# A change to a kernel

A Trainium2 kernel in raw Bass. Each change is traced through the code before it is run; then its result is given, and at the end why.

## The inputs

From the reference program:

~~~python
D_MODEL = 1024
BATCH = 1
SEQ = 256
DEPTH = 2
HEAD_DIM = 64
ROPE_THETA = 500000.0
ROT_DIM = HEAD_DIM // 4
GRID_W = 64
EPS = 1e-6
NEG_INF = -1e30
QBLK = 128
A_HEADS = 3 * D_MODEL // (4 * HEAD_DIM)
A_WIDTH = A_HEADS * HEAD_DIM
A_PATTERNS = ((128, 1), (512, 4), (2048, 16))
B_GROUP_DIM = 64
B_GROUPS = D_MODEL // (4 * B_GROUP_DIM)
B_WIDTH = B_GROUPS * B_GROUP_DIM
B_CHUNK = 128
EVEN_IN = 3 * A_WIDTH + 2 * B_WIDTH
C_HEADS = D_MODEL // (2 * HEAD_DIM)
C_Q_RANK = D_MODEL // 4
C_KV_RANK = D_MODEL // 8
C_NOPE = HEAD_DIM
C_ROPE = HEAD_DIM // 2
C_V = HEAD_DIM
D_HEADS = D_MODEL // (2 * HEAD_DIM)
D_KV_HEADS = 2
D_GROUP = D_HEADS // D_KV_HEADS
D_THETA = 10000.0
ODD_IN = C_Q_RANK + C_KV_RANK + C_ROPE + (D_HEADS + 2 * D_KV_HEADS) * HEAD_DIM
N_EXPERTS = 16
EC_FACTOR = 2
EXPERT_FF = 512
N_Q_HEADS = 8
N_KV_HEADS = 2
GROUP = N_Q_HEADS // N_KV_HEADS
WINDOW = 128
ATTN_BLOCK = WINDOW
Q_WIDTH = N_Q_HEADS * HEAD_DIM
KV_WIDTH = N_KV_HEADS * HEAD_DIM
def setup_inputs(seed=0):
    out = dict(first_inputs(seed))
    for name, value in second_inputs(seed + 1).items():
        if name != "x":
            out[name + "_2"] = value
    return out
def setup_inputs(seed=0):
    import zlib
    import numpy as np
    out = dict(_drawn_inputs(seed))
    spreads = {}
    factors = {'even_gmlp_norm': 2.966,
     'even_b_spatial': 2.881,
     'odd_cq_norm': 8.0,
     'odd_ckv_norm': 8.0,
     'odd_dq_norm': 8.0,
     'odd_dk_norm': 8.0,
     'norm_ffn1_2': 4.677,
     'norm_mix_2': 3.495,
     'norm_ffn2_2': 5.541,
     'attn_sinks_2': 18.126,
     'conv_ln_g_2': 22.343,
     'conv_ln_b_2': 23.126,
     'gate_a_b_2': 51.319,
     'gate_x_b_2': 33.801,
     'norm_final_2': 22.141,
     'conv_b_b_2': 8.0,
     'lru_conv_b_2': 4.944,
     'rel_bias_2': 3.226}
    for name, (base, spread) in spreads.items():
        noise = np.random.default_rng([zlib.crc32(name.encode()), seed]).standard_normal(out[name].shape)
        drawn = base * np.exp(spread * noise) if base else spread * noise
        out[name] = jnp.asarray(drawn.astype(out[name].dtype))
    for name, factor in factors.items():
        out[name] = (out[name] * factor).astype(out[name].dtype)
    return out
~~~

## The kernel

This version passes the check below. Parts that the changes do not touch are left out, as marked.

~~~python
from contextlib import ExitStack
import concourse.bass as bass
import numpy as np
from concourse import mybir
F32 = mybir.dt.float32
F32R = mybir.dt.float32r
ACT = mybir.ActivationFunctionType
ALU = mybir.AluOpType
AX = mybir.AxisListType
P = 128
T = 256
NT = T // P
D = 1024
KD = D // P
SLOT = 4096
RING = 6
EPS, LN_EPS = 1e-6, 1e-5
OFF = -1e30
E, CAP = 16, 32
GRP = P // CAP
FF = 2816
# ... lines 22 to 25 left out
HD = 64
A_HEADS, C_HEADS, G_HEADS, S_HEADS = 12, 8, 8, 8
C_DIM = 96
KW = 31
# ... lines 30 to 33 left out
START, N_SLOTS = {}, 0
for _name, _n in STAGES:
# ... lines 36 to 42 stand in the diff
def columns(parts):
    at, out = 0, {}
# ... lines 45 to 48 left out
PCOL, NPARAM = columns(PARAMS)
CCOL, NCONST = columns(CONSTS)
SPAN = 512
def build(nc, stream, params, consts, buckets, final_rows, x_in, out):
    ctx = ExitStack()
    with ctx:
        def sb(name, shape, dt=F32):
            return ctx.enter_context(nc.sbuf_tensor(name, shape, dt))
        def sem(name):
            return ctx.enter_context(nc.semaphore(name))
# ... lines 59 to 65 left out
        cat = sb("cat", [P, NT, D])
# ... lines 67 to 70 left out
        stat = sb("stat", [P, 256])
        ones = sb("ones", [E, T])
        bank = [ctx.enter_context(nc.psum_tensor(f"bank{i}", [P, 512], F32)) for i in range(8)]
        spread = nc.dram_tensor("spread", [8, SPAN], F32)
        def pc(name):
            return par[:, PCOL[name][0]:PCOL[name][1]]
        def cc(name):
            return con[:, CCOL[name][0]:CCOL[name][1]]
        ident, flip = cc("ident"), cc("flip")
        gains = pc("gains").rearrange("p (n k) -> p n k", k=KD)
        W = work
        def region(at, shape):
            n = int(np.prod(shape))
            ap = W[:, at:at + n]
            if len(shape) == 2:
                return ap.rearrange("p (a b) -> p a b", a=shape[0])
            if len(shape) == 3:
                return ap.rearrange("p (a b c) -> p a b c", a=shape[0], b=shape[1])
            return ap
        def part(name, base, at, shape):
            return nc.alloc_sbuf_tensor_at(name, [P] + shape, F32R, offset=base + 4 * at)
        hT_hi = part("hT_hi", hT_base, 0, [KD, T])
        norm_lo, cat_lo = part("norm_lo", cat_base, 0, [KD, T]), part("cat_lo", xn_base, 0, [KD, T])
        act_hi, act_lo = part("act_hi", work_base, 3072, [2, T]), part("act_lo", work_base, 3584, [2, T])
# ... lines 95 to 102 stand in the diff
        slot_in = [sem(f"slot_in{i}") for i in range(RING)]
        slot_used = [sem(f"slot_used{i}") for i in range(RING)]
# ... lines 105 to 111 left out
        turned = sem("turned")
        turn_out = [sem("turn_out_act"), sem("turn_out_dve")]
        turn_src = sem("turn_src")
# ... lines 115 to 120 left out
        scores_done = sem("scores_done")
        masked_done = sem("masked_done")
        probs_done = sem("probs_done")
# ... lines 124 to 130 stand in the diff
        expert_silu = sem("expert_silu")
        expert_act = sem("expert_act")
# ... lines 133 to 154 left out
        bias_out = sem("bias_out")
# ... lines 156 to 165 left out
        rec_hi, rec_lo = sem("rec_hi"), sem("rec_lo")
        final_in = sem("final_in")
        stored = sem("stored")
        def ge(eng, s, v):
            if v > 0:
                eng.wait_ge(s, v)
        def slot(n):
            return ring[:, n % RING, :]
        def loaded(eng, n):
            eng.wait_ge(slot_in[n % RING], 16 * (n // RING + 1))
        def used(eng, n):
            eng.wait_ge(slot_used[n % RING], n // RING + 1)
# ... lines 178 to 180 left out
        def step(eng, ins):
            ins.then_inc(dve_step, 1)
            dve_steps[0] += 1
            eng.wait_ge(dve_step, dve_steps[0])
        def norm_groups(q):
            groups = []
            for b in range(4):
                pieces = [(xn[:, t, (2 * b + kk) * P:(2 * b + kk + 1) * P], kk * T + t * P, P, P)
                          for kk in range(2) for t in range(NT)]
                outs = [(hT[:, 2 * b + kk, :], (P, kk * T, T), gains[:, q, 2 * b + kk:2 * b + kk + 1])
# ... lines 191 to 199 stand in the diff
            return groups
        def pair_groups(blocks):
            groups = []
# ... lines 203 to 209 left out
        uA = region(0, (NT, FF))
        qkA = region(5632, (12, T))
        A_GROUPS = pair_groups([(lambda t, b=b: uA[:, t, b * P:(b + 1) * P], P, qkA[:, b, :]) for b in range(12)])
# ... lines 213 to 223 left out
        C1_GROUPS = [
            ([(uC[:, t, k * P:(k + 1) * P], k * T + t * P, P, P) for k in range(2) for t in range(NT)],
             [(cT[:, k, :], (P, k * T, T), cg[:, k:k + 1]) for k in range(2)]),
            ([(uC[:, t, 256:384], t * P, P, P) for t in range(NT)], [(cT[:, 2, :], (P, 0, T), cg[:, 2:3])]),
        ]
        C2_GROUPS = pair_groups(
            [(lambda t, h=h: upq[:, t, h * C_DIM:(h + 1) * C_DIM], C_DIM, qcT[0:C_DIM, h, :]) for h in range(C_HEADS)]
            + [(lambda t, h=h: kc[:, t, h, :], C_DIM, kcT[0:C_DIM, h, :]) for h in range(C_HEADS)])
        C3_GROUPS = pair_groups(
            [(lambda t, b=b: uC[:, t, 512 + b * P:640 + b * P], P, dT[:, b, :]) for b in range(4)]
            + [(lambda t, b=b: dkk[:, t, 2 * b:2 * b + 2, :].rearrange("p a b -> p (a b)"), P, dT[:, 4 + b, :])
               for b in range(2)])
# ... lines 236 to 240 left out
        bias_s = region(4728, (S_HEADS, 2 * T))
# ... lines 242 to 246 left out
        S1_GROUPS = pair_groups([(lambda t, b=b: uS[:, t, b * P:(b + 1) * P], P, qkS[:, b, :]) for b in range(4)]
                                + [(lambda t, b=b: dkk[:, t, 2 * b:2 * b + 2, :].rearrange("p a b -> p (a b)"), P,
                                    qkS[:, 4 + b, :]) for b in range(2)])
# ... lines 250 to 272 left out
        top8 = W[0:E, 11296:11304]
        posT = region(11304, (NT, E))
# ... lines 275 to 288 stand in the diff
                signal = turn_lo if name in SPLIT_TURNS else turn_out[g % 2]
                totals[signal.name] = totals.get(signal.name, 0) + 1
                TURN_DONE.append((signal, totals[signal.name]))
        def turn_pe(pe, name, lo=0, hi=None):
            first, end = TURN_AT[name]
            for g in range(first + lo, end if hi is None else first + hi):
                if g >= 4:
                    pe.wait_ge(*TURN_DONE[g - 4])
                for src, at, rows, cols in TURNS[g][0]:
                    last = nc.tensor.transpose(bank[g % 4][0:rows, at:at + cols], src, ident)
                last.then_inc(turned, 1)
        def turn_evac(eng, which, name):
            for g in range(*TURN_AT[name]):
                if g % 2 != which:
                    continue
                eng.wait_ge(turned, g + 1)
                for dst, (rows, at, n), gain in TURNS[g][1]:
                    src = bank[g % 4][0:rows, at:at + n]
                    if which == 0:
                        last = nc.scalar.activation(dst, src, ACT.Copy, scale=1.0 if gain is None else gain)
                    elif gain is None:
                        last = nc.vector.tensor_copy(dst, src)
# ... lines 311 to 318 stand in the diff
                eng.wait_ge(turn_hi, TURN_DONE[g][1])
            low = cat_lo if name.startswith("cat") else norm_lo
            for kk in range(2):
                k = 2 * j + kk
                src, high = bank[g % 4][:, kk * T:(kk + 1) * T], hT_hi[:, k, :]
                gain = None if name.startswith("cat") else gains[:, int(name[1:]), k:k + 1]
                if which == 0:
                    last = nc.scalar.activation(high, src, ACT.Copy, scale=1.0 if gain is None else gain)
                elif gain is None:
                    last = nc.vector.tensor_tensor(low[:, k, :], src, high.bitcast(F32), ALU.subtract)
                else:
                    last = nc.vector.scalar_tensor_tensor(low[:, k, :], src, gain, high.bitcast(F32), ALU.mult,
                                                          ALU.subtract)
            last.then_inc(turn_lo if which else turn_hi, 1)
        def turns_out(eng, name):
            first, end = TURN_AT[name]
            for g in range(max(first, end - 2), end):
                eng.wait_ge(*TURN_DONE[g])
# ... lines 337 to 362 left out
        def split_high(act, name, u, it=0):
# ... lines 364 to 368 left out
            nc.scalar.activation(high_buf(name, u), raw_unit(name, u), ACT.Copy).then_inc(hi_done, 1)
# ... lines 370 to 377 left out
        def low_ready(pe, name, u, it=0):
            n = START[name] + u // 4
            if slot_end(name, u):
                pe.wait_ge(slot_used[n % RING], n // RING + 1 + it)
            else:
# ... lines 383 to 388 stand in the diff
        def up(n, tiles, first, base, stride, width, last):
            return (n, tiles, lambda k: slot(n)[:, base + k * stride:base + k * stride + width],
                    lambda k, t: cT[:, first + k, t * P:(t + 1) * P], width, last)
# ... lines 392 to 408 left out
        def split_stage(m):
            for name in SPLIT_PROJ:
                first, end = PROJ_AT[name]
# ... lines 412 to 420 left out
        def proj_pe(pe, name):
            for m in range(*PROJ_AT[name]):
                n, tiles, rhs, lhs, width, last_use = PROJ[m]
                loaded(pe, n)
                for t in range(NT):
# ... lines 426 to 432 left out
                    else:
# ... lines 434 to 440 stand in the diff
                for t in range(NT):
                    if m >= 2:
                        ge(pe, proj_free[t], freed(m - 2, t))
                if m in LAST_ADDS and name in TAILS:
                    for t in range(NT):
                        for j in range(4):
# ... lines 447 to 451 left out
                            for kk in range(2):
                                for left, right in ((hT_hi, high), (left_lo, high), (hT_hi, low)):
                                    mm = nc.tensor.matmul(proj_bank(m, t)[:, 0:width],
# ... lines 455 to 457 left out
                                                          skip_group_check=True)
# ... lines 459 to 462 left out
                    continue
                for j in range(4):
                    u = 4 * (m - first) + j
# ... lines 466 to 472 stand in the diff
                            for left in (hT_hi, left_lo):
                                nc.tensor.matmul(proj_bank(m, t)[:, 0:width], left[:, 2 * j + kk, t * P:(t + 1) * P],
                                                 high[:, kk, 0:width], start=(j == 0 and kk == 0 and left is hT_hi),
                                                 stop=False, skip_group_check=True)
                    low_ready(pe, name, u)
                    for kk in range(2):
                        for t in range(NT):
                            mm = nc.tensor.matmul(proj_bank(m, t)[:, 0:width], hT_hi[:, 2 * j + kk, t * P:(t + 1) * P],
                                                  low[:, kk, 0:width], start=False, stop=(j == 3 and kk == 1),
                                                  skip_group_check=True)
                    mm.then_inc(unit_used, 1)
        def split_proj(eng, which, name, dst=None, midway=None):
            first, end = PROJ_AT[name]
            part_of = split_low if which else split_high
# ... lines 487 to 493 stand in the diff
                if m + 1 < end:
# ... lines 495 to 498 left out
        def proj_out(eng, m, t):
            if split_stage(m):
                name, c = split_stage(m)
                eng.wait_ge(unit_used, UNIT_BASE[name] + 4 * c + 4)
            elif t == 1 and PROJ[m][5]:
                used(eng, PROJ[m][0])
            else:
                eng.wait_ge(proj_done[t], sum(1 for i in range(m + 1)
                                              if not (t == 1 and PROJ[i][5]) and split_stage(i) is None))
        def proj_copy_one(eng, m, t, dst):
            proj_out(eng, m, t)
            src = proj_bank(m, t)[:, 0:PROJ[m][4]]
            if t == 0:
                nc.scalar.activation(dst, src, ACT.Copy).then_inc(proj_free[t], 1)
            else:
                nc.vector.tensor_copy(dst, src).then_inc(proj_free[t], 1)
        def proj_copy(eng, name, t, dst):
            first, end = PROJ_AT[name]
            for m in range(first, end):
                proj_copy_one(eng, m, t, dst(m - first))
        def projected(eng, name):
            m = PROJ_AT[name][1] - 1
            eng.wait_ge(proj_free[0], freed(m, 0))
            eng.wait_ge(proj_free[1], freed(m, 1))
        def residual_add(v, name):
            first, end = PROJ_AT[name]
            for m in range(first, end):
                for t in range(NT):
                    early = m == end - 1 and t == 0 and name in TAILS
                    if early:
                        v.wait_ge(tail_done, TAILS.index(name) + 1)
# ... lines 530 to 543 left out
        SS, MS, RS = 64, 66, 68
        STAGE_AFTER = {"n2": "c_in", "n4": "ffn0", "n6": "ffn1", "n7": "ffn2", "n9": "ffn3"}
        EARLY = 2
        def norm_act(act, p, name=None):
# ... lines 548 to 554 left out
            if name is not None:
                act.wait_ge(power_out, POWERS[name] + 1)
                nc.scalar.activation(xn[:, 0, :], x[:, 0, :], ACT.Copy, scale=stat[:, RS:RS + 1]).then_inc(xn_done[0], 1)
# ... lines 558 to 561 left out
        def norm_root(v, p, name):
# ... lines 563 to 566 left out
            nc.vector.tensor_scalar(stat[:, MS:MS + 2], stat[:, SS:SS + 2], 1.0 / D, EPS, ALU.mult,
                                    ALU.add).then_inc(power_in, 1)
# ... lines 569 to 593 left out
            return slice(64 * (h % 2), 64 * (h % 2) + 64)
# ... lines 595 to 700 stand in the diff
                h, r = view.shape[1], view.shape[2]
                a, b = region(at, (h, r)), region(at + h * r, (h, r))
# ... lines 703 to 721 left out
        def a_mix_dve(v):
# ... lines 723 to 729 left out
            v.wait_ge(turn_src, 1)
# ... lines 731 to 734 left out
            nc.vector.tensor_scalar(stat[:, 80:88], stat[:, 80:88], 1.0 / HD, EPS, ALU.mult,
                                    ALU.add).then_inc(power_in, 1)
# ... lines 737 to 746 left out
            for g in range(4):
                mixed = bank[0][:, :].rearrange("p (t c) -> p t c", t=NT)[:, :, g * HD:(g + 1) * HD]
                last = nc.vector.scalar_tensor_tensor(cat[:, :, 768 + g * HD:768 + (g + 1) * HD], mixed,
# ... lines 750 to 756 stand in the diff
            split_proj(act, 0, "a_in", lambda c: uA[:, 0, c * 512:c * 512 + PROJ[PROJ_AT["a_in"][0] + c][4]])
            projected(act, "a_in")
# ... lines 759 to 765 stand in the diff
            pe.wait_ge(params_in, 16)
            pe.wait_ge(turn_src, 1)
# ... lines 768 to 771 left out
            for t in range(NT):
                for g in range(4):
# ... lines 774 to 783 stand in the diff
        def c_mix_dve(v):
# ... lines 785 to 791 left out
            nc.vector.tensor_scalar(stat[:, 82:84], stat[:, 82:84], 1.0 / 128, EPS, ALU.mult,
                                    ALU.add).then_inc(power_in, 1)
# ... lines 794 to 799 left out
            last.then_inc(turn_src, 1)
            v.wait_ge(turn_src, 3)
# ... lines 802 to 805 left out
            nc.vector.tensor_scalar(stat[:, 84:104], stat[:, 84:104], 1.0 / HD, EPS, ALU.mult,
                                    ALU.add).then_inc(power_in, 1)
            turn_evac(v, 1, "c1")
            v.wait_ge(power_out, POWERS["heads"] + 1)
# ... lines 810 to 821 left out
            last.then_inc(turn_src, 1)
# ... lines 823 to 834 left out
            last.then_inc(turn_src, 1)
# ... lines 836 to 849 left out
        def c_mix_pe(pe):
            split_proj_pe(pe, "c_in")
            pe.wait_ge(turn_src, 3)
# ... lines 853 to 856 left out
            pe.wait_ge(turn_src, 4)
            turn_pe(pe, "c3")
            pe.wait_ge(turn_src, 5)
# ... lines 860 to 867 stand in the diff
        def moe_pe(pe, l, n0):
# ... lines 869 to 1081 left out
        FFN_TURNS = {"ffn0": "n4", "ffn1": "n6", "ffn2": "n7", "ffn3": "n9"}
# ... lines 1083 to 1164 left out
        def ffn_dve(v, i):
# ... lines 1166 to 1189 left out
            for t in range(NT):
                if t == 0:
                    v.wait_ge(tail_done, TAILS.index(name) + 1)
# ... lines 1193 to 1200 left out
        def s_mix_pe(pe):
            n0 = START["s_in"]
            pe.wait_ge(bucket_in, 32)
            nc.tensor.matmul(bank[0][0:8, :], pc("relb")[0:32, :], onehot, start=True, stop=True).then_inc(spread_done, 1)
# ... lines 1205 to 1226 left out
            pe.wait_ge(turn_src, 6)
            turn_pe(pe, "s1")
            turns_out(pe, "s1")
# ... lines 1230 to 1243 stand in the diff
            act.wait_ge(spread_ready, 1)
            act.dma_start(spread.ap(), spread_sb).then_inc(spread_out, 16)
            act.wait_ge(spread_out, 16)
            for t in range(NT):
                src = bass.AP(tensor=spread, offset=P - P * t, ap=[[1, P], [SPAN, S_HEADS], [1, T]])
                act.dma_start(rows_s[:, :, t * T:(t + 1) * T], src).then_inc(rows_in, 16)
            for c in range(4):
# ... lines 1251 to 1254 left out
                ge(act, wide_dve, c - 1)
                nc.scalar.activation(gate_s[:, c % 2, :], bank[4 + c][:, T:2 * T], ACT.Sigmoid).then_inc(wide_act, 1)
# ... lines 1257 to 1263 stand in the diff
                act.wait_ge(ln_done, 1)
                nc.scalar.activation(cat[:, :, 512:1024], cat[:, :, 512:1024], ACT.Silu).then_inc(conv_cat, 1)
# ... lines 1266 to 1272 stand in the diff
            nc.vector.tensor_tensor(spread_sb, bank[0][0:8, :], off_mask, ALU.add).then_inc(spread_ready, 1)
            def gated(c):
# ... lines 1275 to 1277 left out
            convw = pc("convw").rearrange("p (c j) -> p c j", c=4)
            def taps(first, end):
                for i in range(first, end):
                    j, c = TAPS[i]
                    g = glu[:, c, j:j + T]
                    if j == 0:
                        v.wait_ge(wide_dve, c + 1)
                        tap = nc.vector.tensor_scalar(conv_s[c], g, convw[:, c, 0:1], pc("convb")[:, c:c + 1],
                                                      ALU.mult, ALU.add)
                    else:
                        v.wait_ge(tap_done, i - 1)
                        tap = nc.vector.scalar_tensor_tensor(conv_s[c], g, convw[:, c, j:j + 1], conv_s[c],
                                                             ALU.mult, ALU.add)
                    tap.then_inc(conv_done if i == 4 * KW - 1 else tap_done, 1)
# ... lines 1292 to 1299 left out
            for t in range(NT):
                for b in range(4):
                    last = nc.vector.tensor_copy(dkk[:, t, b, :], uS[:, t, 512 + (b // 2) * HD:576 + (b // 2) * HD])
# ... lines 1303 to 1309 stand in the diff
            step(v, last)
            for t in range(NT):
                last = nc.vector.bn_aggr(stat[:, 148 + 2 * t:150 + 2 * t], stat[:, 136 + 6 * t:142 + 6 * t])
            step(v, last)
            nc.vector.tensor_scalar(stat[:, 80:84], stat[:, 148:152], LN_EPS, None, ALU.add).then_inc(power_in, 1)
# ... lines 1315 to 1320 left out
            step(v, nc.vector.tensor_tensor(ct, ct, pc("lng").unsqueeze(1).to_broadcast([P, NT, 512]), ALU.mult))
            nc.vector.tensor_tensor(ct, ct, pc("lnb").unsqueeze(1).to_broadcast([P, NT, 512]), ALU.add)\
# ... lines 1323 to 1328 left out
        def r_mix_pe(pe):
            n0 = START["r_in"]
# ... lines 1331 to 1612 left out
def constant_columns():
    pos = np.arange(T)
    def tiles(a):
        return a.reshape(NT, P, -1).transpose(1, 0, 2).reshape(P, -1)
# ... lines 1617 to 1620 left out
    count = sum(((gap % d == 0) & (np.abs(gap) // d <= w // (2 * d))).astype(np.int64)
# ... lines 1622 to 1628 stand in the diff
    }
    return np.concatenate([parts[name].reshape(P, n) for name, n in CONSTS], 1).astype(np.float32)
def bucket_rows():
# ... lines 1632 to 1638 left out
    return np.concatenate([onehot, np.tile(window, (8, 1))], 0)
def by_tile(v):
    return v.reshape(-1, P).T
def rows(v):
    return np.broadcast_to(v.reshape(1, -1), (P, v.size))
def param_columns(i):
    gains = [i["norm_mix"][0], i["norm_ffn"][0], i["norm_mix"][1], i["norm_ffn"][1], i["norm_ffn1_2"][0],
             i["norm_mix_2"][0], i["norm_ffn2_2"][0], i["norm_ffn1_2"][1], i["norm_mix_2"][1], i["norm_ffn2_2"][1]]
    relb = np.zeros((P, 8), np.float32)
    relb[0:32] = i["rel_bias_2"]
    parts = {
        "gains": np.concatenate([by_tile(g) for g in gains], 1),
        "router": i["moe_w_router"].reshape(2, KD, P, E).transpose(2, 0, 1, 3),
        "gmlp": rows(i["even_gmlp_norm"][0]),
# ... lines 1653 to 1659 stand in the diff
        "gab": by_tile(i["gate_a_b_2"][0]), "gxb": by_tile(i["gate_x_b_2"][0]), "lam": by_tile(i["lru_lambda_2"][0]),
    }
    return np.ascontiguousarray(np.concatenate([parts[name].reshape(P, n) for name, n in PARAMS], 1))
def weight_stream(i):
    s = np.zeros((N_SLOTS, P, SLOT), np.float32)
    def put(n, pieces):
        w, at = s[n].reshape(P, KD, 512), 0
# ... lines 1667 to 1733 left out
~~~

## The check

Each version is built for the chip and then run in the instruction-level simulator with its race detector on. The run must end, and the outputs must be finite and agree with the reference within bounds. A version can fail by a data race, a semaphore race, a deadlock, NaN or inf, wrong values, a read of memory that it has not written, or a refusal by the build. The simulator fills memory that was never written with NaN and refuses most reads of bytes that still belong to an earlier tile.

## Change 1, to the kernel above

~~~diff
--- before.py
+++ after.py
@@ -36,7 +36,7 @@
     START[_name] = N_SLOTS
     N_SLOTS += _n
 PARAMS = [("gains", 10 * KD), ("router", 2 * KD * E), ("gmlp", 256), ("wsT", 4 * P), ("bs", 4), ("cgain", 3),
-          ("dgain", 640), ("sinks", 8), ("relb", 8), ("convw", 4 * KW), ("convb", 4), ("lng", 512), ("lnb", 512),
+          ("dgain", 640), ("sinks", 16), ("relb", 8), ("convw", 4 * KW), ("convb", 4), ("lng", 512), ("lnb", 512),
           ("rconvw", KD * LW), ("rconvb", KD), ("gab", KD), ("gxb", KD), ("lam", KD)]
 CONSTS = [("ident", P), ("flip", P), ("band", 2 * T), ("ropeA", 4 * 16), ("ropeC", 4 * 32), ("ropeD", 4 * 64),
           ("iota", CAP), ("half", 32)]
@@ -95,8 +95,8 @@
         unit_hi, unit_lo = part("unit_hi", work_base, 5632, [SPLIT, UNIT]), part("unit_lo", work_base, 9728, [SPLIT, UNIT])
         few_hi, few_lo = part("few_hi", cat_base, 0, [2, UNIT]), part("few_lo", work_base, 12312, [2, UNIT])
         TMP = 14848 - 3072
-        probs = region(TMP, (3, NT * T))
-        probsT = region(TMP + 2048, (2, 512))
+        probs = region(TMP, (3, 2, NT * T))
+        PROBS_T = {"a": region(9728, (2, 2 * NT * T)), "s": region(9728, (2, 2 * NT * T)), "c": cat}
         const_in = sem("const_in")
         params_in = sem("params_in")
         x_loaded = sem("x_loaded")
@@ -124,7 +124,8 @@
         probs_turned = sem("probs_turned")
         probsT_done = sem("probsT_done")
         heads_done = sem("heads_done")
-        cat_done = sem("cat_done")
+        norm_done = sem("norm_done")
+        cat_hi, cat_low = sem("cat_hi"), sem("cat_low")
         route_pe, route_act, route_dve = sem("route_pe"), sem("route_act"), sem("route_dve")
         staged = sem("staged")
         expert_gu = sem("expert_gu")
@@ -191,9 +192,9 @@
                         for kk in range(2)]
                 groups.append((pieces, outs))
             return groups
-        def cat_groups():
+        def cat_groups(first):
             groups = []
-            for b in range(4):
+            for b in range(first, 4):
                 pieces = [(cat[:, t, (2 * b + kk) * P:(2 * b + kk + 1) * P], kk * T + t * P, P, P)
                           for kk in range(2) for t in range(NT)]
                 groups.append((pieces, [(hT[:, 2 * b:2 * b + 2, :].rearrange("p a b -> p (a b)"), (P, 0, 512), None)]))
@@ -275,14 +276,14 @@
         silu_f = region(2048, (2, T))
         act_f = region(2560, (2, T))
         TURNS, TURN_AT = [], {}
-        for name, groups in (("n0", norm_groups(0)), ("a", A_GROUPS), ("cat_a", cat_groups()), ("n1", norm_groups(1)),
-                             ("n2", norm_groups(2)), ("c1", C1_GROUPS), ("c3", C3_GROUPS), ("c2", C2_GROUPS), ("cat_c", cat_groups()),
+        for name, groups in (("n0", norm_groups(0)), ("a", A_GROUPS), ("cat_a", cat_groups(3)), ("n1", norm_groups(1)),
+                             ("n2", norm_groups(2)), ("c1", C1_GROUPS), ("c3", C3_GROUPS), ("c2", C2_GROUPS),
                              ("n3", norm_groups(3)), ("n4", norm_groups(4)), ("n5", norm_groups(5)),
-                             ("s1", S1_GROUPS), ("cat_s", cat_groups()), ("n6", norm_groups(6)),
+                             ("s1", S1_GROUPS), ("cat_s", cat_groups(2)), ("n6", norm_groups(6)),
                              ("n7", norm_groups(7)), ("n8", norm_groups(8)), ("n9", norm_groups(9))):
             TURN_AT[name] = (len(TURNS), len(TURNS) + len(groups))
             TURNS += groups
-        SPLIT_TURNS = ("n0", "cat_a", "n2", "cat_c", "n4", "cat_s", "n6", "n7", "n9")
+        SPLIT_TURNS = ("n0", "cat_a", "n2", "n4", "cat_s", "n6", "n7", "n9")
         TURN_DONE, totals = [], {}
         for name, (first, end) in TURN_AT.items():
             for g in range(first, end):
@@ -311,8 +312,9 @@
                     else:
                         last = nc.vector.tensor_scalar(dst, src, gain, None, ALU.mult)
                 last.then_inc(turn_out[which], 1)
+        CAT_FROM = {"cat_a": 3, "cat_s": 2}
         def split_evac(eng, which, name, j):
-            g = TURN_AT[name][0] + j
+            g = TURN_AT[name][0] + j - CAT_FROM.get(name, 0)
             if which == 0:
                 eng.wait_ge(turned, g + 1)
             else:
@@ -383,6 +385,15 @@
                 pe.wait_ge(lo_done, LOW_BASE[name] + low_count(name, u) + (PASS_UNITS - RING) * it)
         PROJ, PROJ_AT = [], {}
         SPLIT_PROJ = {"a_in": "n0", "a_out": "cat_a", "c_in": "n2", "c_out": "cat_c", "s_out": "cat_s", "r_out": None}
+        TURNED_FROM = {"cat_a": 3, "cat_c": 4, "cat_s": 2}
+        def left_ready(pe, name, j):
+            turns = SPLIT_PROJ[name]
+            if turns is None:
+                pe.wait_ge(rec_lo, j + 1)
+            elif j < TURNED_FROM.get(turns, 0):
+                pe.wait_ge(cat_low, PAIR_AT[turns[-1]] + 2 * j + 2)
+            else:
+                pe.wait_ge(*TURN_DONE[TURN_AT[turns][0] + j - TURNED_FROM.get(turns, 0)])
         def plain(n, width, last=True):
             w = slot(n).rearrange("p (k n) -> p k n", k=KD)
             return (n, KD, lambda k: w[:, k, 0:width], lambda k, t: hT[:, k, t * P:(t + 1) * P], width, last)
@@ -434,7 +445,6 @@
                         mm.then_inc(proj_done[t], 1)
         def split_proj_pe(pe, name):
             first, end = PROJ_AT[name]
-            turns = TURN_AT[SPLIT_PROJ[name]][0] if SPLIT_PROJ[name] else None
             left_lo = norm_lo if name in ("a_in", "c_in") else cat_lo
             for m in range(first, end):
                 width = PROJ[m][4]
@@ -466,7 +476,7 @@
                     high = high_buf(name, u).rearrange("p (k c) -> p k c", k=2)
                     low = low_buf(name, u).rearrange("p (k c) -> p k c", k=2)
                     if m == first:
-                        pe.wait_ge(*(TURN_DONE[turns + j] if SPLIT_PROJ[name] else (rec_lo, j + 1)))
+                        left_ready(pe, name, j)
                     high_ready(pe, name, u)
                     for kk in range(2):
                         for t in range(NT):
@@ -487,7 +497,8 @@
             for j in range(4):
                 if j == 2 and midway is not None:
                     midway()
-                split_evac(eng, which, SPLIT_PROJ[name], j)
+                if name != "a_out" and j >= TURNED_FROM.get(SPLIT_PROJ[name], 0):
+                    split_evac(eng, which, SPLIT_PROJ[name], j)
                 if j >= EARLY or name not in STAGE_AFTER.values():
                     part_of(eng, name, j)
             for m in range(first, end):
@@ -595,106 +606,163 @@
         band = cc("band")
         HEADS = {
             "a": [(qkA[half_rows(h), h // 2, :], qkA[half_rows(h), 6 + h // 2, :],
-                   lambda s, h=h: uA[:, s, 1536 + h * HD:1536 + (h + 1) * HD], HD ** -0.5, band, None, h * HD)
+                   lambda s, h=h: uA[:, s, 1536 + h * HD:1536 + (h + 1) * HD], HD ** -0.5, lambda t: band[:, t * T:(t + 1) * T])
                   for h in range(A_HEADS)],
             "c": [(qcT[0:C_DIM, h, :], kcT[0:C_DIM, h, :], lambda s, h=h: upkv[:, s, h * P + HD:(h + 1) * P],
-                   C_DIM ** -0.5, None, None, h * HD) for h in range(C_HEADS)]
+                   C_DIM ** -0.5, None) for h in range(C_HEADS)]
                  + [(dT[half_rows(h), h // 2, :], dT[half_rows(h), 4 + h // 4, :],
                      lambda s, h=h: uC[:, s, 1152 + (h // 4) * HD:1152 + (h // 4 + 1) * HD],
-                     HD ** -0.5, None, None, 512 + h * HD) for h in range(G_HEADS)],
+                     HD ** -0.5, None) for h in range(G_HEADS)],
             "s": [(qkS[half_rows(h), h // 2, :], qkS[half_rows(h), 4 + h // 4, :],
                    lambda s, h=h: uS[:, s, 640 + (h // 4) * HD:640 + (h // 4 + 1) * HD],
-                   HD ** -0.5, bias_s[:, h, :], h, h * HD) for h in range(S_HEADS)],
+                   HD ** -0.5, lambda t, h=h: bias_s[:, h, t * T:(t + 1) * T]) for h in range(S_HEADS)],
         }
-        HEAD_AT = {"a": 0, "c": A_HEADS, "s": A_HEADS + C_HEADS + G_HEADS}
-        SINK_NEG = 128
-        def attend_pe(pe, name):
-            g0, heads = HEAD_AT[name], HEADS[name]
-            for i in range(len(heads) + 3):
-                if i < len(heads):
-                    g, (q, k, *_) = g0 + i, heads[i]
-                    ge(pe, masked_done, g - 1)
+        PAIRS = {name: len(heads) // 2 for name, heads in HEADS.items()}
+        PAIR_AT = {"a": 0, "c": PAIRS["a"], "s": PAIRS["a"] + PAIRS["c"]}
+        SINK_NEG = 216
+        def pair_stat(g, what):
+            at = 20 * (g % 3) + 4 * ("top", "sums", "sink", "sink_exp", "rsum").index(what)
+            return stat[:, at:at + 4]
+        def score_bank(g, hh):
+            return bank[4 + 2 * (g % 2) + hh]
+        def scores_pe(pe, name, i):
+            g, heads = PAIR_AT[name] + i, HEADS[name][2 * i:2 * i + 2]
+            ge(pe, probs_done, g - 1)
+            for t in range(NT):
+                for hh, (q, k, *_) in enumerate(heads):
+                    mm = nc.tensor.matmul(score_bank(g, hh)[:, t * T:(t + 1) * T], q[:, t * P:(t + 1) * P], k,
+                                          start=True, stop=True)
+            mm.then_inc(scores_done, 1)
+        def turn_probs_pe(pe, name, i):
+            g = PAIR_AT[name] + i
+            pe.wait_ge(norm_done, g + 1)
+            for hh in range(2):
+                ge(pe, probsT_done, 2 * g - 1 + hh)
+                for s in range(NT):
                     for t in range(NT):
-                        mm = nc.tensor.matmul(bank[4 + g % 2][:, t * T:(t + 1) * T], q[:, t * P:(t + 1) * P], k,
-                                              start=True, stop=True)
-                    mm.then_inc(scores_done, 1)
-                if 2 <= i < len(heads) + 2:
-                    g = g0 + i - 2
-                    pe.wait_ge(probs_done, g + 1)
-                    ge(pe, probsT_done, g - 1)
-                    for s in range(NT):
-                        for t in range(NT):
-                            mm = nc.tensor.matmul(bank[6 + g % 2][:, s * T + t * P:s * T + (t + 1) * P],
-                                                  probs[:, g % 3, t * T + s * P:t * T + (s + 1) * P], ident,
-                                                  start=True, stop=True)
-                    mm.then_inc(probs_turned, 1)
-                if i >= 3:
-                    g, v = g0 + i - 3, heads[i - 3][2]
-                    pe.wait_ge(probsT_done, g + 1)
-                    ge(pe, cat_done, g - 1)
-                    for t in range(NT):
-                        for s in range(NT):
-                            mm = nc.tensor.matmul(bank[2 + g % 2][:, t * HD:(t + 1) * HD],
-                                                  probsT[:, g % 2, s * T + t * P:s * T + (t + 1) * P], v(s),
-                                                  start=(s == 0), stop=(s == NT - 1))
-                    mm.then_inc(heads_done, 1)
-        def attend_act(act, name):
-            g0, heads = HEAD_AT[name], HEADS[name]
-            for i in range(len(heads) + 2):
-                if i < len(heads):
-                    g, at = g0 + i, 16 * ((g0 + i) % 4)
-                    act.wait_ge(masked_done, g + 1)
-                    for t in range(NT):
-                        row = probs[:, g % 3, t * T:(t + 1) * T]
-                        last = nc.scalar.activation(row, row, ACT.Exp, bias=stat[:, at + t:at + t + 1],
-                                                    accum_out=stat[:, at + 2 + t:at + 3 + t])
-                    if heads[i][5] is not None:
-                        last = nc.scalar.activation(stat[:, at + 6:at + 8], stat[:, at + 4:at + 6], ACT.Exp)
-                    last.then_inc(probs_done, 1)
+                        mm = nc.tensor.transpose(bank[hh][:, s * T + t * P:s * T + (t + 1) * P],
+                                                 probs[:, g % 3, hh, t * T + s * P:t * T + (s + 1) * P], ident)
+                mm.then_inc(probs_turned, 1)
+        def weigh_pe(pe, name, i):
+            g, heads = PAIR_AT[name] + i, HEADS[name][2 * i:2 * i + 2]
+            ge(pe, cat_low, g - 1)
+            for s in range(NT):
+                for hh in range(2):
+                    if s == 0:
+                        pe.wait_ge(probsT_done, 2 * g + hh + 1)
+                    at = hh * NT * T + s * T
+                    mm = nc.tensor.matmul(bank[2 + g % 2][64 * hh:64 * hh + 64, 0:T], heads[hh][2](s),
+                                          PROBS_T[name][:, g % 2, at:at + T], start=(s == 0), stop=(s == NT - 1),
+                                          skip_group_check=True)
+            mm.then_inc(heads_done, 1)
+        def attend_pe(pe, name, between=None):
+            n = PAIRS[name]
+            scores_pe(pe, name, 0)
+            scores_pe(pe, name, 1)
+            if between is not None:
+                between()
+            for i in range(n):
+                if i >= 1 and i + 1 < n:
+                    scores_pe(pe, name, i + 1)
+                turn_probs_pe(pe, name, i)
+                if i >= 1:
+                    weigh_pe(pe, name, i - 1)
+            weigh_pe(pe, name, n - 1)
+        def exp_act(act, name, i):
+            g, heads = PAIR_AT[name] + i, HEADS[name][2 * i:2 * i + 2]
+            act.wait_ge(masked_done, g + 1)
+            top, sums = pair_stat(g, "top"), pair_stat(g, "sums")
+            for hh, head in enumerate(heads):
+                for t in range(NT):
+                    row, c = probs[:, g % 3, hh, t * T:(t + 1) * T], 2 * hh + t
+                    masked = head[4] is not None
+                    src = row if masked else score_bank(g, hh)[:, t * T:(t + 1) * T]
+                    last = nc.scalar.activation(row, src, ACT.Exp, bias=top[:, c:c + 1], scale=1.0 if masked else head[3],
+                                                accum_out=sums[:, c:c + 1])
+            if name == "s":
+                last = nc.scalar.activation(pair_stat(g, "sink_exp"), pair_stat(g, "sink"), ACT.Exp)
+            last.then_inc(probs_done, 1)
+        def probsT_act(act, name, i):
+            g = PAIR_AT[name] + i
+            ge(act, heads_done, g - 1)
+            for hh in range(2):
+                act.wait_ge(probs_turned, 2 * g + hh + 1)
+                nc.scalar.activation(PROBS_T[name][:, g % 2, hh * 512:(hh + 1) * 512], bank[hh][:, :],
+                                     ACT.Copy).then_inc(probsT_done, 1)
+        def heads_hi_act(act, name, i):
+            g = PAIR_AT[name] + i
+            act.wait_ge(heads_done, g + 1)
+            nc.scalar.activation(hT_hi[:, i, :], bank[2 + g % 2][:, 0:T], ACT.Copy).then_inc(cat_hi, 1)
+        def attend_act(act, name, between=None):
+            n = PAIRS[name]
+            for i in range(n):
+                exp_act(act, name, i)
+                if i == 0 and between is not None:
+                    between()
+                if i >= 1:
+                    probsT_act(act, name, i - 1)
                 if i >= 2:
-                    g = g0 + i - 2
-                    act.wait_ge(probs_turned, g + 1)
-                    ge(act, heads_done, g - 1)
-                    nc.scalar.activation(probsT[:, g % 2, :], bank[6 + g % 2][:, :], ACT.Copy).then_inc(probsT_done, 1)
-        def attend_dve(v, name, between=None):
-            g0, heads = HEAD_AT[name], HEADS[name]
-            for i in range(len(heads) + 3):
-                if i < len(heads):
-                    scale, bias, sink = heads[i][3:6]
-                    g, at = g0 + i, 16 * ((g0 + i) % 4)
-                    v.wait_ge(scores_done, g + 1)
-                    ge(v, probs_turned, g - 2)
-                    if bias is None:
-                        step(v, nc.vector.tensor_scalar(probs[:, g % 3, :], bank[4 + g % 2][:, :], scale, None,
-                                                        ALU.mult))
-                    else:
-                        step(v, nc.vector.scalar_tensor_tensor(probs[:, g % 3, :], bank[4 + g % 2][:, :], scale,
-                                                               bias, ALU.mult, ALU.add))
-                    top = nc.vector.tensor_reduce(stat[:, at:at + 2],
-                                                  probs[:, g % 3, :].rearrange("p (t s) -> p t s", t=NT), AX.X,
-                                                  ALU.max, negate=True)
-                    if sink is not None:
-                        step(v, top)
-                        step(v, nc.vector.tensor_scalar(stat[:, at:at + 2], stat[:, at:at + 2],
-                                                        stat[:, SINK_NEG + sink:SINK_NEG + sink + 1], None, ALU.min))
-                        top = nc.vector.tensor_scalar(stat[:, at + 4:at + 6], stat[:, at:at + 2],
-                                                      pc("sinks")[:, sink:sink + 1], None, ALU.add)
-                    top.then_inc(masked_done, 1)
-                if i >= 3:
-                    g, at = g0 + i - 3, 16 * ((g0 + i - 3) % 4)
-                    v.wait_ge(probs_done, g + 1)
-                    sums = stat[:, at + 2:at + 4]
-                    if heads[i - 3][5] is not None:
-                        step(v, nc.vector.tensor_tensor(sums, sums, stat[:, at + 6:at + 8], ALU.add))
-                    step(v, nc.vector.reciprocal(stat[:, at + 8:at + 10], sums))
-                    v.wait_ge(heads_done, g + 1)
-                    col = heads[i - 3][6]
-                    nc.vector.tensor_tensor(cat[:, :, col:col + HD],
-                                            bank[2 + g % 2][:, 0:NT * HD].rearrange("p (t c) -> p t c", t=NT),
-                                            stat[:, at + 8:at + 10].unsqueeze(2).to_broadcast([P, NT, HD]),
-                                            ALU.mult).then_inc(cat_done, 1)
+                    heads_hi_act(act, name, i - 2)
+            probsT_act(act, name, n - 1)
+            heads_hi_act(act, name, n - 2)
+            heads_hi_act(act, name, n - 1)
+        def masked_dve(v, name, i):
+            g, heads = PAIR_AT[name] + i, HEADS[name][2 * i:2 * i + 2]
+            v.wait_ge(scores_done, g + 1)
+            top = pair_stat(g, "top")
+            for hh, head in enumerate(heads):
+                if head[4] is None:
+                    last = nc.vector.tensor_reduce(top[:, 2 * hh:2 * hh + 2],
+                                                   score_bank(g, hh)[:, :].rearrange("p (t s) -> p t s", t=NT), AX.X,
+                                                   ALU.max)
+                    continue
+                ge(v, probs_turned, 2 * (g - 2))
+                for t in range(NT):
+                    c = 2 * hh + t
+                    last = nc.vector.tensor_tensor_reduce(probs[:, g % 3, hh, t * T:(t + 1) * T],
+                                                          score_bank(g, hh)[:, t * T:(t + 1) * T], head[4](t), head[3], OFF,
+                                                          ALU.add, ALU.max, top[:, c:c + 1])
+            step(v, last)
+            if name == "s":
+                step(v, nc.vector.scalar_tensor_tensor(top, top, -1.0, stat[:, SINK_NEG + 4 * i:SINK_NEG + 4 * i + 4],
+                                                       ALU.mult, ALU.min))
+                last = nc.vector.tensor_tensor(pair_stat(g, "sink"), top, pc("sinks")[:, 4 * i:4 * i + 4], ALU.add)
+            else:
+                last = nc.vector.tensor_scalar(top, top, -heads[0][3] if heads[0][4] is None else -1.0, None, ALU.mult)
+            last.then_inc(masked_done, 1)
+        def norm_probs_dve(v, name, i):
+            g = PAIR_AT[name] + i
+            v.wait_ge(probs_done, g + 1)
+            sums, rsum = pair_stat(g, "sums"), pair_stat(g, "rsum")
+            if name == "s":
+                step(v, nc.vector.tensor_tensor(sums, sums, pair_stat(g, "sink_exp"), ALU.add))
+            step(v, nc.vector.reciprocal(rsum, sums))
+            for hh in range(2):
+                for t in range(NT):
+                    row, c = probs[:, g % 3, hh, t * T:(t + 1) * T], 2 * hh + t
+                    last = nc.vector.tensor_scalar(row, row, rsum[:, c:c + 1], None, ALU.mult)
+            last.then_inc(norm_done, 1)
+        def heads_lo_dve(v, name, i):
+            g = PAIR_AT[name] + i
+            v.wait_ge(cat_hi, g + 1)
+            nc.vector.tensor_tensor(cat_lo[:, i, :], bank[2 + g % 2][:, 0:T], hT_hi[:, i, :].bitcast(F32),
+                                    ALU.subtract).then_inc(cat_low, 1)
+        def attend_dve(v, name, between=None, first=None):
+            n = PAIRS[name]
+            masked_dve(v, name, 0)
+            masked_dve(v, name, 1)
+            if first is not None:
+                first()
+            for i in range(n):
+                norm_probs_dve(v, name, i)
+                if i >= 1 and i + 1 < n:
+                    masked_dve(v, name, i + 1)
+                if i >= 2:
+                    heads_lo_dve(v, name, i - 2)
                 if between is not None:
                     between(i)
+            heads_lo_dve(v, name, n - 2)
+            heads_lo_dve(v, name, n - 1)
         def rope(v, items, half, signal=None, at=TMP):
             temps = []
             for view, cos, sin in items:
@@ -750,7 +818,7 @@
                                                       pc("bs")[:, g:g + 1], gate_u[:, :, g * HD:(g + 1) * HD],
                                                       ALU.add, ALU.mult)
             last.then_inc(turn_src, 1)
-            attend_dve(v, "a")
+            attend_dve(v, "a", first=lambda: split_evac(v, 1, "cat_a", 3))
             split_proj(v, 1, "a_out")
             residual_add(v, "a_out")
         def a_mix_act(act):
@@ -759,7 +827,7 @@
             act.wait_ge(params_in, 16)
             nc.scalar.activation(uA[:, :, 2304:2816], uA[:, :, 2304:2816], ACT.Gelu_apprx_tanh).then_inc(gelu_done, 1)
             turn_evac(act, 0, "a")
-            attend_act(act, "a")
+            attend_act(act, "a", lambda: split_evac(act, 0, "cat_a", 3))
             split_proj(act, 0, "a_out")
         def a_mix_pe(pe):
             split_proj_pe(pe, "a_in")
@@ -774,10 +842,11 @@
                     mm = nc.tensor.matmul(bank[0][:, t * 256 + g * HD:t * 256 + (g + 1) * HD], wsT[:, g, :],
                                           gate_v[:, t, g * HD:(g + 1) * HD], start=True, stop=True)
             mm.then_inc(gating_done, 1)
-            attend_pe(pe, "a")
-            pe.wait_ge(turn_src, 2)
-            pe.wait_ge(cat_done, HEAD_AT["a"] + A_HEADS)
-            turn_pe(pe, "cat_a")
+            def gated_turn():
+                pe.wait_ge(turn_src, 2)
+                turn_pe(pe, "cat_a")
+                pe.wait_ge(*TURN_DONE[TURN_AT["cat_a"][0]])
+            attend_pe(pe, "a", gated_turn)
             split_proj_pe(pe, "a_out")
         ropeC = cc("ropeC").rearrange("p (n t c) -> p n t c", n=2, t=NT)
         ropeD = cc("ropeD").rearrange("p (n t c) -> p n t c", n=2, t=NT)
@@ -860,8 +929,6 @@
             turn_pe(pe, "c2")
             turns_out(pe, "c2")
             attend_pe(pe, "c")
-            pe.wait_ge(cat_done, HEAD_AT["c"] + C_HEADS + G_HEADS)
-            turn_pe(pe, "cat_c")
             split_proj_pe(pe, "c_out")
         router = pc("router").rearrange("p (l k e) -> p l k e", l=2, k=KD)
         iota = cc("iota")
@@ -1230,14 +1297,13 @@
             pe.wait_ge(bias_out, S_HEADS)
             attend_pe(pe, "s")
             pe.wait_ge(conv_done, 1)
+            pe.wait_ge(cat_low, PAIR_AT["s"] + PAIRS["s"])
             for t in range(NT):
                 for c in range(4):
                     mm = nc.tensor.transpose(conv_bank[t][:, c * P:(c + 1) * P], conv_s[c][:, t * P:(t + 1) * P], ident)
             mm.then_inc(conv_turned, 1)
-            pe.wait_ge(cat_done, HEAD_AT["s"] + S_HEADS)
-            turn_pe(pe, "cat_s", 0, 2)
             pe.wait_ge(conv_cat, 1)
-            turn_pe(pe, "cat_s", 2, 4)
+            turn_pe(pe, "cat_s")
             split_proj_pe(pe, "s_out")
         def s_mix_act(act):
             n0 = START["s_in"]
@@ -1257,7 +1323,7 @@
             proj_copy(act, "s_in", 0, lambda c: (uS[:, 0, 0:512], uS[:, 0, 512:768])[c])
             for h in range(S_HEADS):
                 act.wait_ge(bias_done, h + 1)
-                nc.scalar.activation(bias_s[:, h, :], bank[4 + h % 4][:, :], ACT.Copy).then_inc(bias_out, 1)
+                nc.scalar.activation(bias_s[:, h, :], bank[4 + h % 4][:, :], ACT.Copy, scale=HD ** 0.5).then_inc(bias_out, 1)
             turn_evac(act, 0, "s1")
             attend_act(act, "s")
             def conv_silu():
@@ -1266,7 +1332,7 @@
             split_proj(act, 0, "s_out", midway=conv_silu)
         def s_mix_dve(v):
             v.wait_ge(x_ready, 4)
-            step(v, nc.vector.tensor_scalar(stat[:, SINK_NEG:SINK_NEG + 8], pc("sinks"), -1.0, None, ALU.mult))
+            step(v, nc.vector.tensor_scalar(stat[:, SINK_NEG:SINK_NEG + 16], pc("sinks"), -1.0, None, ALU.mult))
             nc.vector.memset(gluf, 0.0)
             v.wait_ge(spread_done, 1)
             v.wait_ge(bucket_in, 32)
@@ -1303,7 +1369,7 @@
             last.then_inc(turn_src, 1)
             taps(84, 104)
             turn_evac(v, 1, "s1")
-            attend_dve(v, "s", lambda i: taps(104 + 2 * i, min(106 + 2 * i, 4 * KW)))
+            attend_dve(v, "s", lambda i: taps(104 + 5 * i, 109 + 5 * i))
             v.wait_ge(conv_turned, 1)
             for t in range(NT):
                 last = nc.vector.bn_stats(stat[:, 136 + 6 * t:142 + 6 * t], conv_bank[t][:, :])
@@ -1622,7 +1688,7 @@
                 for w, d in ((128, 1), (512, 4), (2048, 16)))
     band = np.where(count > 0, np.log(np.maximum(count, 1)), OFF).astype(np.float32)
     parts = {
-        "ident": np.eye(P), "flip": np.eye(P)[::-1], "band": tiles(band),
+        "ident": np.eye(P), "flip": np.eye(P)[::-1], "band": tiles(band * 8),
         "ropeA": table([rope_table(pos, 16, 500000.0)]), "ropeC": table([rope_table(pos, 32, 500000.0)]),
         "ropeD": table([rope_table(pos // 64, 32, 10000.0), rope_table(pos % 64, 32, 10000.0)]),
         "iota": np.tile(np.arange(CAP), (P, 1)), "half": np.full((P, 32), -0.5),
@@ -1653,7 +1719,7 @@
         "wsT": i["even_w_spatial"][0].transpose(2, 0, 1), "bs": i["even_b_spatial"][0].T,
         "cgain": np.concatenate([by_tile(i["odd_cq_norm"][0]), by_tile(i["odd_ckv_norm"][0])], 1),
         "dgain": np.concatenate([rows(i["odd_dq_norm"][0])] * 8 + [rows(i["odd_dk_norm"][0])] * 2, 1),
-        "sinks": rows(i["attn_sinks_2"][0]), "relb": relb,
+        "sinks": rows(np.repeat(i["attn_sinks_2"][0], NT)), "relb": relb,
         "convw": i["conv_b_w_2"][0].reshape(KW, 4, P).transpose(2, 1, 0), "convb": by_tile(i["conv_b_b_2"][0]),
         "lng": rows(i["conv_ln_g_2"][0]), "lnb": rows(i["conv_ln_b_2"][0]),
         "rconvw": i["lru_conv_w_2"][0].reshape(LW, KD, P).transpose(2, 1, 0), "rconvb": by_tile(i["lru_conv_b_2"][0]),
~~~

### Trace

1. Hunks, in order.
 - PARAMS: "sinks" 8 to 16 columns.
 - `probs` becomes (3, 2, 512) at 11776; `PROBS_T` is 9728..11776 of work for a and s, `cat` for c.
 - Semaphores: `cat_done` goes; `norm_done`, `cat_hi`, `cat_low` come.
 - `cat_groups(first)`: cat_a keeps 1 group, cat_s 2, cat_c none.
 - `CAT_FROM`, `left_ready`, `split_proj` and `split_proj_pe` follow.
 - Attention is rewritten by pairs: scores in banks 4-7, transposes in 0-1, heads in 2-3.
 - Mixers: `gated_turn`, conv order, bias scale, band times 8, taps by 5, sinks repeated.

2. Space. The `probs` end is 11776+3*2*512 = 14848; the old end was 13824+1024 = 14848. `PROBS_T` is 2*1024, ending at 11776, where `probs` begins. `par` grows by 32 bytes per partition. Sizes: ring 98304, work 59392, four 8 KiB buffers 32768, par about 11964, con 5120, stat and ones 2048, near 209600 of about 212,800. Some tensors are left out, so no total can be formed; only 32 bytes are added.

3. Turn numbering. n0 is 0-3, a 4-9, cat_a 10, n1 11-14, n2 15-18, c1 19-20, c3 21-23, c2 24-31, n3 32-35, n4 36-39, n5 40-43, s1 44-46, cat_s 47-48. Parities flip for c1, c3 and s1. Do the engines still agree? `turn_evac` uses `g % 2 != which` and the signal is `turn_out[g % 2]`, both from the same g, and totals are rebuilt. `split_evac` takes 10+3-3 = 10 for cat_a and 47+2-2 = 47 for cat_s. Agreement holds.

4. `gated_turn`. Group 10 uses bank 2 and waits TURN_DONE[6]. PE issues scores 0 and 1, waits `turn_src` 2 (the DVE gating increment, before `attend_dve`), transposes, then waits for `turn_lo`. ACT reaches its `split_evac` after exp 0, which needs only masked 0. DVE reaches its own after masked 0 and 1, which need scores 0 and 1. No cycle. Bank 2 is free again before weigh 0.

5. PE/DVE/ACT loop, n = 6. PE: scores 0, 1; turn 0; scores 2 (`probs_done` >= 1), turn 1, weigh 0; scores 3, turn 2, weigh 1; and so on. DVE: masked 0, 1; norm 0; norm 1, masked 2; norm 2, masked 3, lo 0. ACT: exp 0; exp 1, T 0; exp 2, T 1, hi 0. Can turn 2 stall? It needs `norm_done` 3, from exp 2, and `probsT_done` 3, from T 1, after turn 1: both come earlier. Weigh 2 needs `cat_low` 1, lo 0, after hi 0, after weigh 0. Masked 3 needs `probs_turned` 2, turn 0. At the end weigh 5 needs `cat_low` 4, lo 3, which DVE runs at i = 5 after hi 3, itself after weigh 3. T 5 needs `heads_done` 4, weigh 3. It drains. With n = 4 the same order ends at lo 2 and lo 3.

6. Does c lose a wait? `continue` skips `ge(v, probs_turned, 2 * (g - 2))`, and ACT then writes `probs[:, g % 3]` directly. Before exp i, ACT ran `probsT_act` i-2, which waited `probs_turned, 2 * g + hh + 1` for pair g-2, hence pair g-3 is out of the slot. At c's first pairs (g = 6, 7, 8) the slots held 3, 4, 5, all turned in a. Closed by ACT's own earlier wait.

7. Banks. Scores of g go to 4+2*(g%2)+hh. `ge(pe, probs_done, g - 1)` frees pair g-2, and `probs_done` follows the DVE read through `masked_done`. In c both DVE and ACT read the score bank, but ACT waits `masked_done, g + 1` first. The two heads start at partitions 0 and 64, so are different row tiles; they write different banks, which the Trainium skill's PSUM page requires. Banks 0-1: `probsT_done` 2g-1+hh covers the last copy of that same hh. Banks 2-3: `cat_low` g-1 covers pair g-2, and DVE reads only after `cat_hi`. No pair of engines is left open.

8. `weigh_pe` starts hh 0 at partitions 0-63 and hh 1 at 64-127 of one bank. Does the second `start` wipe the first group's bits? The PSUM page states that clearing covers the bank only over the 32-partition quadrants written; these are quadrants 0-1 and 2-3. Both groups sum correctly. Shapes: V [128, 64] against probsT [128, 256] gives [64, 256] in rows 64*hh, which is block i of the transposed cat: column 128i+64hh+d = h*HD+d. c fills 8 blocks, a 6 plus gating in 6-7, s 4 plus conv in 4-7.

9. Arithmetic. With the reduce read as (in0 add in1) times scale, the score plus 8*band times 0.125 is score*scale+band; `scale=HD ** 0.5` does it for the bias. OFF becomes -8e30 and back, finite. The Trainium skill does not state this operand order; the factor 8 fits only that reading. In s, top becomes min(-top, -sink), sink+top is exponentiated, and the index 4i+2hh+t matches the repeat by NT. In c the negated top times `heads[0][3]` pairs like heads (boundary at pair 4). Normalising before the transpose divides each query row by its own sum.

10. Stat. Slots reach 60, below SS 64; 216..232 is clear of bn at 136..152. Slot g%3: masked i+1 follows norm i, so pair i-2's exp has ended; ACT's sums for g come after the turn of g-2, which followed `norm_done`. Each DVE result read next has a `step`.

11. `left_ready`: a, j = 0..2 waits 2, 4, 6; c waits 8..14; s, j = 0, 1 waits 16 and 18, with PAIR_AT s = 14. Totals are 6, 14, 18. `cat_low` implies `cat_hi`.

12. hT_hi and cat_lo (over xn) are now written during attention, formerly after it. Could live operands sit there? The placement of qcT, kcT and conv_s is left out. If qcT were hT by head, block i would be written after weigh i, when heads up to 2i+1 have been scored; that survives. For a, only uA and qkA (to 8704) remain live. For s, bias_s ends at 8824; conv_s is unseen, and whether it reaches 9728 or xn cannot be settled. That s avoids `cat`, as c does not, hints that conv_s is in `cat`.

13. Tail of s. Taps 104..124 in four fives equals 4*KW. PE waits `conv_done` and `cat_low` 18, transposes, then turns groups 47, 48 into banks 3, 0 after `conv_cat`, when the LN reads are over. ACT's early `split_high` writes from 5632 over bias_s, whose last read precedes `heads_done` 18. DVE's `split_low` writes from 9728 only after its last lo, itself behind the last weigh.

14. Weighing: no printed line yields a fault. The riskiest new access is ACT's direct write of `probs` in c, closed by `act.wait_ge(probs_turned, 2 * g + hh + 1)`. The unseen placements of step 12 and the reduce's operand order remain as doubt. A pass is the forecast.

Verdict before the run: it passes the check (chance of passing: 76 in 100).

### Result

The version passed the check. It also gave the right result on a Trainium2 chip.

## Why change 1 passed

A near version failed with a data race:

~~~text
PsumBankConflict: PSUM bank conflict (core 0): Activation READ(bank2) and the earlier DVE READ(bank2) both use PSUM bank 2, partitions 0-31, and nothing orders them: the earlier instruction is DVE instruction #158 and engine Activation is only synchronized with DVE instructions through #157.
Prior Instruction I-2057 : DVE TensorTensor wait:S[cat_hi]>=5 out=[dt.float32r@cat_lo_51_set+1024:[[2048, 128], [1, 256]]] in=[dt.float32@bank2_set:[[512, 128], [1, 256]], dt.float32@hT_hi_49_set+1024:[[2048, 128], [1, 256]]] op=AluOpType.subtract  update:S[cat_low]++1
[cut]
~~~

From that version to this one:

~~~diff
--- before.py
+++ after.py
@@ -498,5 +498,5 @@
                 if j == 2 and midway is not None:
                     midway()
-                if j >= TURNED_FROM.get(SPLIT_PROJ[name], 0):
+                if name != "a_out" and j >= TURNED_FROM.get(SPLIT_PROJ[name], 0):
                     split_evac(eng, which, SPLIT_PROJ[name], j)
                 if j >= EARLY or name not in STAGE_AFTER.values():
~~~

The easiest place to break is bank 2 at the end of attention a. Gating group 10 uses `bank[g % 4]`, bank 2, and is now evacuated inside attention, by the callbacks `split_evac(act, 0, "cat_a", 3)` and `split_evac(v, 1, "cat_a", 3)`. `split_proj` must not evacuate it again, and `if name != "a_out" and ...` ensures that.

The near version lacked this test, so j = 3 ran `split_evac` again after attention. Its wait, `turned` at 11, was long satisfied. The named DVE instruction I-2057, with `S[cat_hi]>=5` and offset 1024 = 4*256, is `heads_lo_dve` for pair 4, which reads `bank[2 + g % 2]`, bank 2. ACT's last link to DVE there is `heads_done` 6; weigh 5 waited only for `cat_low` 4, which is pair 3's. That fits "only synchronized with DVE instructions through #157". The Activation read is cut from the message, but the one line that differs takes away only the repeated `split_evac`, which on ACT reads bank 2, so it is that read.

The deciding rule, two engines on one bank and quadrant must be ordered, reads included, stands in the message and in the Trainium skill's PSUM page. The repeat would also overwrite block 6 of `hT_hi` and `cat_lo` with head data, since weigh 4 wrote columns 0 to 255 of bank 2. Block 7 would be taken again from columns 256 to 511, which `weigh_pe` does not write and which still hold the gating. This was inferred, not run.

The trace in hindsight. The forecast was right. Steps 4, 5 and 7 carried it: the callback turn cannot deadlock, the loop drains, and banks 2 and 3 are released through `cat_low`. Two details are wrong, without harm to the verdict. Step 7's "start at partitions 0 and 64" does not hold for the first four pairs of c, where both heads use `qcT[0:C_DIM, h, :]` and start at partition 0. Step 3's list of flipped parities leaves out c2, for one, which began at group 27 before and begins at 24 now. The gap is the `name != "a_out"` guard: step 4 places the callback evacuation, but nothing asks whether `split_proj` repeats it, and step 7's "No pair of engines is left open" tests the attention accesses alone. Step 2 rested on unprinted sizes, such as that of `work`; step 9 on the reduce's operand order; step 12 on unseen placements, with a guess about `conv_s`. The pass settles these doubts for the simulator, and the right chip result agrees for values.

To carry over. When an evacuation of a shared PSUM bank moves from a later stage into a callback, check that the old site no longer runs it: its semaphore wait is already satisfied, so that wait does not order a repeat against the bank's new user.
